# A change to a kernel

A Trainium2 kernel in raw Bass. Each change is traced through the code before it is run; then its result is given, and at the end why.

## The inputs

From the reference program:

~~~python
D_MODEL = 1024
BATCH = 1
SEQ = 256
DEPTH = 4
N_MIXERS = 3
N_FOX_LAYERS = (DEPTH + 2) // 3
N_HGRN_LAYERS = (DEPTH + 1) // 3
N_CONV_LAYERS = DEPTH // 3
FOX_HEADS = 16
FOX_HEAD_DIM = D_MODEL // FOX_HEADS
FOX_BLOCK = 128
FOX_IN_WIDTH = 3 * D_MODEL + FOX_HEADS
FORGET_BIAS_INIT = 1.0
HGRN_EXPAND = 128
HGRN_HEADS = D_MODEL // HGRN_EXPAND
HGRN_KEY_DIM = HGRN_EXPAND
HGRN_VAL_DIM = D_MODEL // HGRN_HEADS
HGRN_KEY_WIDTH = HGRN_HEADS * HGRN_KEY_DIM
HGRN_VAL_WIDTH = HGRN_HEADS * HGRN_VAL_DIM
HGRN_IN_WIDTH = 2 * HGRN_KEY_WIDTH + 2 * HGRN_VAL_WIDTH
HGRN_CHUNK = 64
CONV_WIDTH = 3
N_GROUPS = 4
EXPERTS_PER_GROUP = 8
N_EXPERTS = N_GROUPS * EXPERTS_PER_GROUP
TOP_K = 2
EXPERT_DIM = 256
DEEPNORM_ALPHA = (2 * DEPTH) ** 0.25
DEEPNORM_BETA = (8 * DEPTH) ** -0.25
LN_EPS = 1e-5
RMS_EPS = 1e-6
kernel_name = 'hybrid_fox_hgrn2_shortconv_hmoe_deepnorm'
_drawn_inputs = setup_inputs
def setup_inputs(seed: int = 0) -> dict:
    key = jax.random.key(seed)
    ks = jax.random.split(key, 22)
    d = D_MODEL
    return {
        'x': _normal(ks[0], (BATCH, SEQ, d), 1.0),
        'ln_mix_g': 1.0 + _normal(ks[1], (DEPTH, d), 0.02),
        'ln_mix_b': _normal(ks[2], (DEPTH, d), 0.02),
        'ln_ffn_g': 1.0 + _normal(ks[3], (DEPTH, d), 0.02),
        'ln_ffn_b': _normal(ks[4], (DEPTH, d), 0.02),
        'fox_w_in': _normal(ks[5], (N_FOX_LAYERS, d, FOX_IN_WIDTH), d ** -0.5),
        'fox_b_f': FORGET_BIAS_INIT + _normal(ks[6], (N_FOX_LAYERS, FOX_HEADS), 0.1),
        'fox_w_out': _normal(ks[7], (N_FOX_LAYERS, d, d), d ** -0.5 * DEEPNORM_BETA),
        'hgrn_w_in': _normal(ks[8], (N_HGRN_LAYERS, d, HGRN_IN_WIDTH), d ** -0.5),
        'hgrn_lb_logits': _normal(ks[9], (DEPTH, HGRN_KEY_WIDTH), 0.1),
        'hgrn_norm_g': 1.0 + _normal(ks[10], (N_HGRN_LAYERS, HGRN_VAL_DIM), 0.02),
        'hgrn_w_out': _normal(ks[11], (N_HGRN_LAYERS, HGRN_VAL_WIDTH, d), HGRN_VAL_WIDTH ** -0.5 * DEEPNORM_BETA),
        'conv_w_in': _normal(ks[12], (N_CONV_LAYERS, d, 3 * d), d ** -0.5),
        'conv_w': _normal(ks[13], (N_CONV_LAYERS, CONV_WIDTH, d), CONV_WIDTH ** -0.5),
        'conv_w_out': _normal(ks[14], (N_CONV_LAYERS, d, d), d ** -0.5 * DEEPNORM_BETA),
        'moe_w_group': _normal(ks[15], (DEPTH, d, N_GROUPS), d ** -0.5),
        'moe_b_group': _normal(ks[16], (DEPTH, N_GROUPS), 0.01),
        'moe_w_expert': _normal(ks[17], (DEPTH, d, N_EXPERTS), d ** -0.5),
        'moe_b_expert': _normal(ks[18], (DEPTH, N_EXPERTS), 0.01),
        'moe_w_gate': _normal(ks[19], (DEPTH, N_EXPERTS, d, EXPERT_DIM), d ** -0.5),
        'moe_w_up': _normal(ks[20], (DEPTH, N_EXPERTS, d, EXPERT_DIM), d ** -0.5),
        'moe_w_down': _normal(ks[21], (DEPTH, N_EXPERTS, EXPERT_DIM, d), EXPERT_DIM ** -0.5 * DEEPNORM_BETA),
    }
def setup_inputs(seed=0):
    import zlib
    import numpy as np
    out = dict(_drawn_inputs(seed))
    spreads = {}
    factors = {'fox_b_f': 3.877,
     'hgrn_lb_logits': 6.402,
     'hgrn_norm_g': 7.12,
     'moe_b_group': 8.0,
     'moe_b_expert': 8.0}
    for name, (base, spread) in spreads.items():
        noise = np.random.default_rng([zlib.crc32(name.encode()), seed]).standard_normal(out[name].shape)
        drawn = base * np.exp(spread * noise) if base else spread * noise
        out[name] = __import__('jax').numpy.asarray(drawn.astype(out[name].dtype))
    for name, factor in factors.items():
        out[name] = (out[name] * factor).astype(out[name].dtype)
    return out
~~~

## The kernel

This version passes the check below. Parts that the changes do not touch are left out, as marked.

~~~python
import math
from contextlib import ExitStack
import numpy as np
import concourse.bass as bass
from concourse import mybir
F32 = mybir.dt.float32
I32 = mybir.dt.int32
ACT = mybir.ActivationFunctionType
ALU = mybir.AluOpType
AX = mybir.AxisListType.X
P = 128
D = 1024
KD = D // P
T = 256
TC = T // P
DEPTH = 4
HEADS, HD = 16, 64
# ... lines 18 to 23 left out
HB = 512
NH = D // HB
LN_EPS, RMS_EPS = 1e-5, 1e-6
ALPHA = float((2 * DEPTH) ** 0.25)
BIG = 1e30
QE = 4
W = P // QE
# ... lines 31 to 35 left out
UNIT = 4096
RING = 6
EARLY = 5
# ... lines 39 to 43 left out
KINDS = [layer % 3 for layer in range(DEPTH)]
# ... lines 45 to 54 left out
    e0, e1, e2, e3, e4, last = range(RING, SLOTS)
# ... lines 56 to 103 left out
SHARED = KD * T + MIXER_TABLES + KD * (NG + NE)
MOE_SCRATCH = UNIT - SHARED
EARLY_AT = 4944
O_AT = 10240
TABLES_AT = EARLY_AT + EARLY * UNIT - TABLES.shape[1]
AHEAD = 3
LAG, HELD = 4, 5
# ... lines 111 to 117 stand in the diff
    def __init__(self):
        self.no, self.bank, self.drains = {}, {}, {}
        self.of = {"A": 0, "V": 0}
        self.user, self.before = {}, {}
    def add(self, key, bank, drainers):
        self.no[key] = len(self.no) + 1
        self.bank[key], self.drains[key] = bank, []
        for d in drainers:
            self.of[d] += 1
            self.drains[key].append((d, self.of[d]))
        self.before[key] = self.user.get(bank)
        self.user[bank] = key
    def mark(self, name, banks):
        self.before[name] = [self.user[b] for b in banks if b in self.user]
# ... lines 132 to 135 left out
def plan():
# ... lines 137 to 139 left out
        turn[0] += 1
        return base + turn[0] % n
    def transposed_x(j):
# ... lines 143 to 150 stand in the diff
            f.add(("xT", 2 * l, 0, half), 1 + half, X_DRAINS(2 * l, 0, half))
        f.add(("out", l, 4), OUT_BANKS[4], "V")
        for half in range(2):
            f.add(("xT", 2 * l, 1, half), (3, 0)[half], X_DRAINS(2 * l, 1, half))
# ... lines 155 to 161 left out
    for l in range(DEPTH):
        kind = KINDS[l]
        if kind == 0:
            for name, drainer in (("q", "A"), ("k", "V")):
# ... lines 166 to 222 left out
FILLS = plan()
def build(nc, a, out):
    with ExitStack() as ctx:
        def sb(name, shape, dt=F32):
            return ctx.enter_context(nc.sbuf_tensor(name, shape, dt))
        def sem(name):
            return ctx.enter_context(nc.semaphore(name))
# ... lines 230 to 234 left out
        work = memory[:, SHARED:]
# ... lines 236 to 239 left out
        psum = ctx.enter_context(nc.psum_tensor("psum", [P, 8, HB], F32))
# ... lines 241 to 246 left out
        alpha_i, causal, iota, rev, join = (table(n) for n in ("alpha", "causal", "iota", "rev", "join"))
        def region(t, at, shape):
            n = int(np.prod(shape))
            v = t[:, at:at + n]
            if len(shape) == 1:
                return v
            names = "abcd"[:len(shape)]
            spec = f"p ({' '.join(names)}) -> p {' '.join(names)}"
            return v.rearrange(spec, **{k: s for k, s in zip(names[:-1], shape[:-1])})
        xT = region(memory, 0, [KD, T])
# ... lines 257 to 265 left out
        wf = region(work, EARLY_AT - KD * W, [KD, W])
        f_parts = region(extra, 608, [T])
        bf = region(small, 176, [HEADS])
        fox_sums = region(work, O_AT + 608, [4, KD // 2, P])
# ... lines 270 to 274 left out
        fox_parts = region(work, EARLY_AT + (EARLY - 2) * UNIT, [2, KD // 2, HB])
        out_sums = {k: region(work, 0 if k == 2 else 2048, [4, KD // 2, P]) for k in range(3)}
        out_parts = {0: region(work, EARLY_AT + (EARLY - 1) * UNIT, [2, KD // 2, HB]),
                     1: region(extra, 0, [2, KD // 2, HB]),
                     2: region(work, EARLY_AT + UNIT, [2, KD // 2, HB])}
        hgrn_sums = region(extra, 7168, [4, KD // 2, P])
        g45 = region(extra, 9216, [HH, T // 8, 2])
        g3 = region(extra, 9728, [HH, T // 8, 2])
        g23 = region(extra, 10240, [HH, T // 8])
# ... lines 284 to 289 stand in the diff
        i_sb = region(work, 6144, [TC, D])
        sg_sb = region(work, 8192, [TC, D])
        lbs = region(work, O_AT, [2, D])
        lb_diag = region(work, 6144, [KD, P])
        tables = region(work, TABLES_AT, [TABLES.shape[1]])
# ... lines 295 to 304 left out
        bT = region(work, 0, [KD, T])
# ... lines 306 to 347 left out
        const_in, b_in, w_r_in, wf_in, taps_in, lb_in, cum_in, norm_in = (
            sem(n) for n in ("const_in", "b_in", "w_r_in", "wf_in", "taps_in", "lb_in", "cum_in", "norm_in"))
        x_in = [sem(f"x_in{c}") for c in range(TC)]
        affine_in, last_in, tables_in, spans_in, soon_in = (sem(n) for n in ("affine_in", "last_in", "tables_in", "spans_in", "soon_in"))
        unit_in = [sem(f"unit_in{s}") for s in range(SLOTS)]
        part_in, half_in = [sem(f"part_in{s}") for s in range(1, PARTS)], sem("half_in")
        unit_used, half_ready = sem("unit_used"), sem("half_ready")
        columns_used, columns_ready = sem("columns_used"), sem("columns_ready")
        pair_gathered, pair_ready = sem("pair_gathered"), sem("pair_ready")
        bank_filled = sem("bank_filled")
        drained_by = {"A": sem("drained_act"), "V": sem("drained_dve")}
        x_ready, z_ready = [sem(f"x_ready{c}") for c in range(TC)], sem("z_ready")
        nmr_ready, last_ready = sem("nmr_ready"), sem("last_ready")
        var_ready, seed_ready = sem("var_ready"), sem("seed_ready")
        ones_set = sem("ones_set")
        residual_made = sem("residual_made")
        dve_step, act_step = sem("dve_step"), sem("act_step")
        lfz_ready, lfe_ready, lf_ready = sem("lfz_ready"), sem("lfe_ready"), sem("lf_ready")
# ... lines 366 to 371 stand in the diff
            sem(n) for n in ("sg_ready", "qd_ready", "kd_ready", "ssq_ready", "on_ready"))
        ssqe_ready, rms_seed = sem("ssqe_ready"), sem("rms_seed")
        on_soon, pool_step = sem("on_soon"), sem("pool_step")
        odd_ready, level_picked = sem("odd_ready"), sem("level_picked")
        products_made, two_ready = sem("products_made"), sem("two_ready")
        pad_set, y_conv = sem("pad_set"), sem("y_conv")
        dge_ready, ege_ready, picked_ready, most_ready = (sem(n) for n in ("dge_ready", "ege_ready", "picked_ready", "most_ready"))
        rank_ready = sem("rank_ready")
        MOE = ("sel_ready", "gathered", "xw_ready", "silu_ready", "h_ready", "hT_filled", "hT_ready",
               "y0_ready", "y1_ready", "sel_made")
        first = {n: sem(f"{n}_1") for n in MOE}
        more = {n: sem(f"{n}_n") for n in MOE + ("combined", "shifted")}
        first["unit_used"], more["unit_used"] = unit_used, sem("unit_used_n")
        more_in = [sem(f"more_in{s}") for s in range(RING)]
        out_written = sem("out_written")
        def spare(sems):
            return FREE if sems is more else 0
        def filled(key):
            return bank_filled, FILLS.no[key]
        def drained(key, part=-1):
            engine, count = FILLS.drains[key][part]
            return drained_by[engine], count
        def nmr_count(j, c):
            return 3 * (j // 2) + (c + 1 if j % 2 == 0 else TC + 1)
        def bank(key, n=HB, at=0):
            return psum[:, FILLS.bank[key], at:at + n]
# ... lines 398 to 406 left out
        def mix_used(l, m):
            kind = KINDS[l]
# ... lines 409 to 503 left out
        def _(pool):
# ... lines 505 to 515 left out
            def load_last_affine():
                l = DEPTH - 1
                pool.wait_ge(*moe_used(l, [v for v in range(NQ * QU) if SLOT_OF["moe", l, v] == RING][-1]))
                for g, name in enumerate(("ln_ffn_g", "ln_ffn_b")):
                    pool.dma_start(affine[:, g, :], a[name][l].partition_broadcast(P)).then_inc(last_in, 16)
            steps = [0]
            def step(ins):
                steps[0] += 1
                ins.then_inc(pool_step, 1)
                pool.wait_ge(pool_step, steps[0])
            def norm_soon(l):
# ... lines 527 to 535 left out
                pool.wait_ge(*drained(("pv", l, SOON - 1)))
                for c in range(TC):
                    o = o_sb[:, c, 0:SOON * HK].rearrange("p (h v) -> p h v", v=HK)
                    nc.gpsimd.tensor_tensor(o, o, rms[:, c, 0:SOON].unsqueeze(2).to_broadcast([P, SOON, HK]), ALU.mult).then_inc(on_soon, 1)
            pool.dma_start(affine_t[:].rearrange("p j g k -> p (j g k)"), a["affine"]).then_inc(affine_in, 16)
            for l in range(DEPTH):
                kind, j = KINDS[l], KINDS[:l].count(KINDS[l])
                if kind == 0 and l == 0:
                    forget_loads(j)
                if l == 0:
                    pool.wait_ge(part_in[-1], 16)
# ... lines 547 to 552 stand in the diff
                    pool.wait_ge(x_ready[1], 4 * l)
                if kind == 0:
                    if l:
                        forget_loads(j)
                    nc.gpsimd.memset(qa[64:66, :, :], 1.0).then_inc(ones_set, 1)
                    pool.wait_ge(*drained(("fparts", l)))
                    nc.gpsimd.memset(ka[64:66, :, :], 1.0).then_inc(ones_set, 1)
                    pool.wait_ge(ones_set, 2 * (j + 1))
                    pool.wait_ge(*drained(("cum", l)))
                    pool.dma_start(qa[65:66, :, :], cum[0:HEADS, 1:2, :]).then_inc(cum_in, 16)
                    pool.dma_start(ka[64:65, :, :], cum[0:HEADS, 0:1, :]).then_inc(cum_in, 16)
                    for h in range(HEADS):
                        pool.wait_ge(rsum_ready, j * HEADS + h + 1)
                        for c, cols in enumerate((slice(0, P), slice(P, 3 * P))):
                            e = sm[:, h % HELD, cols]
                            ins = nc.gpsimd.tensor_tensor(e, e, rsum[:, h % 4, c:c + 1].to_broadcast([P, cols.stop - cols.start]), ALU.mult)
# ... lines 569 to 600 left out
        def _(pe):
# ... lines 602 to 604 left out
            def free(key):
                before = FILLS.before[key]
                for b in before if isinstance(before, list) else [before] if before else []:
                    for part in range(len(FILLS.drains[b])):
                        pe.wait_ge(*drained(b, part))
# ... lines 610 to 617 left out
            def x_transposes(j, c, half):
                if j < 0:
                    pe.wait_ge(x_in[c], 16)
                else:
                    pe.wait_ge(x_ready[c], 2 * j + (2 if c and j % 2 == 0 else half + 1))
                transposes(("xT", j, c, half), [x[:, c, (4 * half + i) * P:(4 * half + i + 1) * P] for i in range(4)])
# ... lines 624 to 643 left out
            def seven_products(l, n, name, sums, parts, between=None):
                left, right = (slot("mix", l, n + h).rearrange("p (k c) -> p k c", k=KD) for h in range(NH))
                low, high = slice(0, KD // 2), slice(KD // 2, KD)
# ... lines 647 to 653 left out
                for p, at, _ in PRODUCTS:
# ... lines 655 to 657 left out
                    free(key)
# ... lines 659 to 664 left out
                    for k in range(KD // 2):
                        if n == 0 and p in (1, 2):
                            wait_xT(2 * l - 1, 0, (KD // 2) * (p - 1) + k)
                        last = nc.tensor.matmul(bank(key), tokens[:, k, :], weights[:, k, :],
                                                start=(k == 0 and p not in (6, 7, 3)), stop=(k == KD // 2 - 1), skip_group_check=True)
                    last.then_inc(bank_filled, 1)
            def residual(chunks=range(TC)):
                for c in chunks:
                    for k in range(KD):
# ... lines 674 to 685 stand in the diff
                low, high = slice(0, KD // 2), slice(KD // 2, KD)
                sums, parts = out_sums[KINDS[l]], out_parts[KINDS[l]]
                part_count, sum_count = 4 * l, 4 * SUMS.index(("out", l))
                def product(p, tokens, weights, begins, halfway=None):
                    for k in range(KD // 2):
                        if halfway and k >= KD // 2 - 2:
                            halfway(k - (KD // 2 - 2))
                        if p in (1, 2):
                            lhs_wait(KD // 2 * (p - 1) + k)
                        last = nc.tensor.matmul(bank(("out", l, p)), tokens[:, k, :], weights[:, k, :],
                                                start=(begins and k == 0), stop=(k == KD // 2 - 1), skip_group_check=True)
                    last.then_inc(bank_filled, 1)
                pe.wait_ge(*landed("mix", l, n))
                free(("out", l, 1))
# ... lines 700 to 716 stand in the diff
                free(("out", l, 7))
# ... lines 718 to 724 stand in the diff
                for m in range(2):
                    weights_unit(l, m, "q", 2 * m)
                key = ("fparts", l)
                free(key)
                pe.wait_ge(wf_in, 32 * (j + 1))
                for r in range(KD // QE):
                    for e in range(QE):
                        last = nc.tensor.matmul(psum[W * e:W * (e + 1), FILLS.bank[key], 0:T], wf[:, QE * r + e, :], xT[:, QE * r + e, :],
                                                start=(r == 0), stop=(r == KD // QE - 1))
                last.then_inc(bank_filled, 1)
                weights_unit(l, 2, "k", 0)
                key = ("f", l)
                free(key)
                pe.wait_ge(*drained(("fparts", l)))
# ... lines 739 to 741 left out
                last.then_inc(bank_filled, 1)
# ... lines 743 to 749 left out
                nc.tensor.matmul(psum[0:HEADS, FILLS.bank[key], P:T], lf[:, 1, :], tri,
                                 start=False, stop=True).then_inc(bank_filled, 1)
# ... lines 752 to 764 left out
                for h in range(AHEAD, HEADS + LAG + 2):
                    if h < HEADS:
                        scores(h)
                    if LAG <= h < HEADS + LAG:
                        g = h - LAG
                        key = ("PT", l, g)
                        free(key)
# ... lines 772 to 774 left out
                        last.then_inc(bank_filled, 1)
                    if h >= LAG + 3 and h % 2:
                        pair = (h - LAG - 1) // 2 - 1
                        key = ("O", l, pair)
                        free(key)
                        if pair == 0:
                            pe.wait_ge(*drained(("v", l, 3)))
                        for g in (2 * pair, 2 * pair + 1):
                            pe.wait_ge(*drained(("PT", l, g)))
                        for keys in range(TC):
                            for s in range(2):
                                g = 2 * pair + s
                                to = psum[s * HD:(s + 1) * HD, FILLS.bank[key], keys * P:T]
# ... lines 788 to 799 stand in the diff
                pe.wait_ge(diag_ready, 1)
                pe.wait_ge(tables_in, 16 * (l + 1))
                for h in range(NH):
                    free(("lb", l, h))
                    nc.tensor.matmul(bank(("lb", l, h)), ones, lb_diag.rearrange("p m k -> p (m k)")[:, h * HB:(h + 1) * HB],
                                     start=True, stop=True).then_inc(bank_filled, 1)
# ... lines 806 to 814 left out
                pe.wait_ge(*drained(("q", l, 3)))
                pe.wait_ge(log_ready, 4)
                pe.wait_ge(spans_in, 16)
                for h in range(HH + 2):
                    if h < HH:
                        lfh = [fg[:, c, h * P:(h + 1) * P] for c in range(TC)]
                        for c in range(TC):
                            key = ("E", l, h, c)
                            free(key)
                            nc.tensor.matmul(bank(key), lfh[c], spans[:, 0:HB], start=True, stop=True).then_inc(bank_filled, 1)
# ... lines 825 to 828 left out
                    if 1 <= h <= HH:
# ... lines 830 to 836 left out
                        for c in range(TC):
# ... lines 838 to 851 left out
                            last.then_inc(bank_filled, 1)
# ... lines 853 to 857 left out
                        last.then_inc(bank_filled, 1)
                    if h >= 2:
                        g = h - 2
                        key = ("pv", l, g)
                        free(key)
                        if g == 0:
                            pe.wait_ge(*drained(("i", l, 3)))
                        pe.wait_ge(*drained(("X", l, g)))
                        pe.wait_ge(*drained(("dg", l, g)))
# ... lines 867 to 869 left out
                        nc.tensor.matmul(bank(key, P, P), scT[:, g % 2, 1, :], ih[1],
                                         start=False, stop=True).then_inc(bank_filled, 1)
                    if h == HH:
# ... lines 873 to 883 stand in the diff
                output_projection(l, oT, lambda k: pe.wait_ge(*drained(("oT", l, 0, k // 4))) if k % 4 == 0 else None, last_heads)
            def convolution(l):
# ... lines 886 to 896 stand in the diff
                    for c in range(TC):
                        last = nc.tensor.matmul(psum[:, to, (at + i) * P:(at + i + 1) * P], x[:, c, k * P:(k + 1) * P], sel[:, par, c, :],
                                                start=(c == 0), stop=(c == TC - 1))
# ... lines 900 to 908 left out
            def quad(sems, n, par, slots, ahead, last_quad, first_quad=False):
                pe.wait_ge(sems["h_ready"], n + FREE)
                for u in range(GU):
# ... lines 912 to 920 left out
                    for kk in range(KD // GU):
                        k = u * (KD // GU) + kk
                        for e in range(QE):
                            rows = slice(W * e, W * (e + 1))
# ... lines 925 to 944 left out
                def down(h):
# ... lines 946 to 949 left out
                    for j in range(FC):
                        for e in range(QE):
                            rows = slice(W * e, W * (e + 1))
# ... lines 953 to 964 left out
                def down_columns(b):
                    w = slots[GU + 1][0].rearrange("p (b j e c) -> p b e j c", b=2, e=QE, j=FC)
                    for j in range(FC):
                        for e in range(QE):
                            rows = slice(W * e, W * (e + 1))
# ... lines 970 to 1060 left out
        def _(act):
            steps = [0]
            def step(ins):
                steps[0] += 1
                ins.then_inc(act_step, 1)
                act.wait_ge(act_step, steps[0])
            def drain(key, dst, src, func=ACT.Copy, **kw):
                act.wait_ge(*filled(key))
                nc.scalar.activation(dst, src, func, **kw).then_inc(drained_by["A"], 1)
            def scaled(j, k, dst, src):
                return nc.scalar.activation(dst, src, ACT.Identity, scale=affine_t[:, j, 0, k:k + 1], bias=affine_t[:, j, 1, k:k + 1])
            def x_drains(j, chunks):
                for c in chunks:
                    for half in range(2):
# ... lines 1075 to 1078 left out
                        if X_DRAINS(j, c, half) == "AA":
                            act.wait_ge(*filled(key))
                            for i in range(4):
                                ins = scaled(j, 4 * half + i, xT[:, 4 * half + i, c * P:(c + 1) * P], bank(key, P, i * P))
                                if i % 2:
                                    ins.then_inc(drained_by["A"], 1)
            def o_drains(l, parts):
                for c, half in parts:
                    key = ("oT", l, c, half)
                    drain(key, oT[:, 4 * half:4 * half + 4, c * P:(c + 1) * P], bank(key).rearrange("p (k t) -> p k t", k=4))
            def seven_drains(name, l, to, products=(1, 6, 5, 7)):
                for p in products:
                    h, c = {1: (0, 0), 6: (1, 0), 5: (1, 1), 7: (0, 1)}[p]
                    drain((name, l, p), to[:, c, h * HB:(h + 1) * HB], bank((name, l, p)))
            def gate_blocks(name, l, to, func):
                for (h, c), p in zip(JOINED, (2, 4, 4, 3)):
                    act.wait_ge(*drained((name, l, p)))
                    block = to[:, c, h * HB:(h + 1) * HB]
                    nc.scalar.activation(block, block, func).then_inc(gate_ready, 1)
            def inverse_roots(of, mid, to, ready, n, done, **kw):
                act.wait_ge(ready, n)
                step(nc.scalar.activation(mid, of, ACT.Ln, **kw))
                nc.scalar.activation(to, mid, ACT.Exp, scale=-0.5).then_inc(done, 1)
            def root(j, c):
                inverse_roots(mv[:, c, 1:2], lnv[:, c:c + 1], rstd[:, c:c + 1], var_ready, TC * j + c + 1, seed_ready, bias=ln_eps)
            def normalised(j, c, halves):
                act.wait_ge(nmr_ready, nmr_count(j, c))
                for h in halves:
# ... lines 1107 to 1120 stand in the diff
                normalised(2 * l, 1, [0])
                x_drains(2 * l, [1])
            def norm(j):
# ... lines 1124 to 1128 left out
            def attention(l, j):
                for m in range(4):
# ... lines 1131 to 1136 left out
                    ins.then_inc(drained_by["A"], 1)
# ... lines 1138 to 1157 left out
                for h in range(AHEAD, HEADS + LAG):
                    if h >= LAG and h % 2 == 0:
# ... lines 1160 to 1162 left out
                        drain(("PT", l, g), pT[:, g % 4, :], bank(("PT", l, g), 3 * P))
                    if h < HEADS:
                        weigh(h)
            def hgrn(l):
# ... lines 1167 to 1169 left out
                for h in range(NH):
# ... lines 1171 to 1173 left out
                    nc.scalar.activation(lbs[:, 0, cols], bank(key), ACT.Copy).then_inc(drained_by["A"], 1)
                for m in range(4):
                    drain(("q", l, m), qT[:, 2 * m:2 * m + 2, :], bank(("q", l, m)).rearrange("p (m t) -> p m t", m=2))
                for c in range(TC):
                    for half in range(2):
                        key = ("kT", l, c, half)
                        act.wait_ge(*filled(key))
                        heads, tokens = slice(4 * half, 4 * half + 4), slice(c * P, (c + 1) * P)
                        gates = bank(key).rearrange("p (k t) -> p k t", k=4)
                        nc.scalar.activation(fT[:, heads, tokens], gates, ACT.Copy)
# ... lines 1184 to 1189 stand in the diff
                seven_drains("i", l, i_sb, [6, 5, 7])
                nc.scalar.preload_act_table_set("natural_log_exp_and_others")
                for h in range(HH + 2):
                    if h < HH:
                        for c in range(TC):
                            key = ("E", l, h, c)
                            drain(key, qk[:, h % 2, c, 0:4, :], bank(key).rearrange("p (i t) -> p i t", i=4), ACT.Exp)
                        key = ("E", l, h, 2)
                        drain(key, qk[:, h % 2, :, CROSS, :], bank(key, T).rearrange("p (c t) -> p c t", c=TC), ACT.Exp)
                    if 1 <= h <= HH:
                        drain(("X", l, h - 1), scT[:, (h - 1) % 2, 2, :], bank(("X", l, h - 1), P))
# ... lines 1201 to 1285 left out
        def _(dve):
            v = nc.vector
            steps = [0]
            def step(ins):
                steps[0] += 1
                ins.then_inc(dve_step, 1)
                dve.wait_ge(dve_step, steps[0])
# ... lines 1293 to 1313 left out
                v.tensor_copy(oT[:, 4:8, P:T], bank(key).rearrange("p (k t) -> p k t", k=4)).then_inc(drained_by["V"], 1)
# ... lines 1315 to 1319 left out
            def norm(j, lhs=None):
# ... lines 1321 to 1337 left out
                def normalised(c, halves=range(NH)):
                    for h in halves:
                        v.tensor_scalar(x[:, c, h * HB:(h + 1) * HB], z[c][h], mv[:, c, 0:1], rstd[:, c:c + 1],
                                        ALU.subtract, ALU.mult).then_inc(x_ready[c], 1)
# ... lines 1342 to 1364 left out
                    normalised(1)
                    if j < 2 * DEPTH - 1:
                        x_drains(j, [1])
# ... lines 1368 to 1401 stand in the diff
                x11, x12, x21, x22 = (tokens[:, half, c * P:(c + 1) * P] for c in range(TC) for half in (low, high))
                s1, s2, s3, s4 = (sums[:, i] for i in range(4))
                v.tensor_tensor(s1, x21, x22, ALU.add).then_inc(sums_ready, 1)
# ... lines 1405 to 1408 left out
            def input_sums(l, sums):
                for c in range(TC):
                    for half in range(2):
                        dve.wait_ge(*drained(("xT", 2 * l - 1, c, half)))
                return token_sums(l, "in", xT, sums)
# ... lines 1414 to 1416 left out
            def blocks(l, n):
                left, right = (slot("mix", l, n + h).rearrange("p (k c) -> p k c", k=KD) for h in range(NH))
# ... lines 1419 to 1437 left out
            def joined(name, l, to, products):
                at = lambda h, c: to[:, c, h * HB:(h + 1) * HB]
                for p in products:
                    key = (name, l, p)
                    h, c, copied = {2: (0, 0, 1), 4: (0, 1, 7), 3: (1, 0, 6)}[p]
                    dve.wait_ge(*drained((name, l, copied)))
                    if p == 4:
                        dve.wait_ge(*drained((name, l, 5)))
                        v.tensor_tensor(at(1, 1), at(1, 1), at(0, 1), ALU.add)
                    dve.wait_ge(*filled(key))
                    v.tensor_tensor(at(h, c), at(h, c), bank(key), ALU.add).then_inc(drained_by["V"], 1)
            def k_drain(l, m):
                key = ("k", l, m)
                dve.wait_ge(*filled(key))
                for s in range(2):
                    ins = v.tensor_copy(ka[0:HD, 4 * m + s:4 * m + s + 3:2, :],
                                        psum[HD * s:HD * (s + 1), FILLS.bank[key], :].rearrange("p (m t) -> p m t", m=2))
# ... lines 1455 to 1460 stand in the diff
                weight_sums(l, 4, "v", fox_parts, (1, 2, 3))
                for m in range(2):
                    k_drain(l, m)
# ... lines 1464 to 1466 left out
                v.tensor_tensor(lf_z, bank(key, TC * HEADS).rearrange("p (c h) -> p c h", c=TC),
                                bf.unsqueeze(1).to_broadcast([P, TC, HEADS]), ALU.add).then_inc(drained_by["V"], 1)
                dve.wait_ge(*drained(key))
# ... lines 1470 to 1480 left out
                v.tensor_scalar(cum[0:HEADS, 1, :], c16, -1.0, None, ALU.mult).then_inc(drained_by["V"], 1)
# ... lines 1482 to 1495 left out
                        v.tensor_copy(pT[:, g % 4, :], bank(key, 3 * P)).then_inc(drained_by["V"], 1)
# ... lines 1497 to 1500 left out
                        v.tensor_copy(oT[:, pair, :], bank(key, T)).then_inc(drained_by["V"], 1)
# ... lines 1502 to 1525 left out
            def hgrn(l):
# ... lines 1527 to 1531 left out
                v.tensor_tensor(lb_diag.rearrange("p k m -> p (k m)").rearrange("p (m k) -> p m k", k=KD),
                                over(ident, KD), lb_v.unsqueeze(1).to_broadcast([P, P, KD]),
                                ALU.mult).then_inc(diag_ready, 1)
                joined("fg", l, fg, (4, 3))
                for i, (h, c) in enumerate(JOINED):
                    f, cols = fg[:, c, h * HB:(h + 1) * HB], slice(h * HB, (h + 1) * HB)
                    dve.wait_ge(gate_ready, i + 1)
# ... lines 1539 to 1544 stand in the diff
                for c in range(TC):
                    for half in range(2):
                        dve.wait_ge(*drained(("kT", l, c, half)))
# ... lines 1548 to 1558 left out
                for i, (h, c) in enumerate(JOINED):
                    g = sg_sb[:, c, h * HB:(h + 1) * HB].rearrange("p (h v) -> p h v", v=HK)
                    dve.wait_ge(gate_ready, 5 + i)
                    v.tensor_tensor(g, g, norm_g.unsqueeze(1).to_broadcast([P, 4, HK]), ALU.mult).then_inc(sg_ready, 1)
# ... lines 1563 to 1565 left out
                for h in range(HH + 2):
# ... lines 1567 to 1591 left out
                    if 1 <= h <= HH:
                        g = h - 1
                        to = scT[:, g % 2, 0:TC, :]
# ... lines 1595 to 1599 left out
                        for i in range(1, NM):
# ... lines 1601 to 1604 left out
                            else:
                                ins.then_inc(drained_by["V"], TC)
                        dve.wait_ge(*drained(("sc", l, g, TC - 1)))
                        dve.wait_ge(*filled(("dg", l, g)))
                        v.copy_predicated(to, both(ident.bitcast(I32)), bank(("dg", l, g), T).rearrange("p (c t) -> p c t", c=TC)).then_inc(drained_by["V"], 1)
                    if h == HH + 1:
                        weight_sums(l, IN_UNITS[1], "out", out_parts[1], (1,))
                    if h >= 2:
# ... lines 1613 to 1617 left out
                        v.tensor_tensor(o_sb[:, :, cols], bank(key, T).rearrange("p (c v) -> p c v", c=TC),
                                        sg_sb[:, :, cols], ALU.mult).then_inc(drained_by["V"], 1)
                dve.wait_ge(*drained(key))
# ... lines 1621 to 1625 left out
                refine(y, val, tmp)
                for c in range(TC):
                    o = o_sb[:, c, SOON * HK:].rearrange("p (h v) -> p h v", v=HK)
                    v.tensor_tensor(o, o, over(rms[:, c, late], HK), ALU.mult).then_inc(on_ready, 1)
                weight_sums(l, IN_UNITS[1], "out", out_parts[1], (2,))
                o_drains(l)
                for c in range(TC):
# ... lines 1633 to 1638 stand in the diff
                for m in range(4):
                    key = ("h", l, m)
                    two = slice(2 * m, 2 * m + 2)
                    dve.wait_ge(*drained(("c", l, m)))
                    dve.wait_ge(*filled(key))
                    v.tensor_tensor(zT[:, two, CW - 1:PADT], bank(key).rearrange("p (m t) -> p m t", m=2),
                                    zT[:, two, CW - 1:PADT],
                                    ALU.mult).then_inc(drained_by["V"], 1)
                    dve.wait_ge(*drained(key))
# ... lines 1648 to 1694 left out
                v.tensor_reduce(cmax, bank(key, NE, 2 * NE), AX, ALU.max).then_inc(drained_by["V"], 1)
# ... lines 1696 to 1771 left out
def packed(inputs):
# ... lines 1773 to 1775 left out
    for l in range(DEPTH):
        kind, j = KINDS[l], KINDS[:l].count(KINDS[l])
# ... lines 1778 to 1794 left out
def packed_affine(inputs):
    rows = [[inputs[f"ln_{sub}_{name}"][l] for name in "gb"] for l in range(DEPTH) for sub in ("mix", "ffn")]
# ... lines 1797 to 1813 left out
~~~

## The check

Each version is built for the chip and then run in the instruction-level simulator with its race detector on. The run must end, and the outputs must be finite and agree with the reference within bounds. A version can fail by a data race, a semaphore race, a deadlock, NaN or inf, wrong values, a read of memory that it has not written, or a refusal by the build. The simulator fills memory that was never written with NaN and refuses most reads of bytes that still belong to an earlier tile.

## Change 1, to the kernel above

~~~diff
--- before.py
+++ after.py
@@ -111,7 +111,7 @@
 SOON = 6
 PRODUCTS = ((1, "x", "A"), (2, "w", "V"), (6, "x", "A"), (5, "z", "A"), (4, "v", "V"), (7, "x", "A"), (3, "z", "V"))
 JOINED = [(0, 0), (1, 1), (0, 1), (1, 0)]
-OUT_BANKS = {1: 0, 2: 4, 6: 0, 5: 5, "r": 7, 3: 5, 7: 0, 4: 6}
+OUT_BANKS = {1: 0, 2: 4, 6: 0, 5: 5, 3: 5, 7: 0, 4: 6}
 SEVEN = [("v", 0), ("fg", 1), ("g", 1), ("i", 1), ("v", 3)]
 SUMS = [("in", 0), ("out", 0), ("in", 1), ("out", 1), ("out", 2), ("in", 3), ("out", 3)]
 class Fills:
@@ -143,8 +143,8 @@
         for c, half in X_ORDER(j):
             f.add(("xT", j, c, half), rot(4), X_DRAINS(j, c, half))
     def out(l, between=lambda: None):
-        for p in (1, 2, 6, 5, "r", 3, 7):
-            f.add(("out", l, p), OUT_BANKS[p], "V" if p in (2, "r", 3) else "A")
+        for p in (1, 2, 6, 5, 3, 7):
+            f.add(("out", l, p), OUT_BANKS[p], "V")
             if p == 1:
                 between()
         for half in range(2):
@@ -284,6 +284,7 @@
         hgrn_parts = region(extra, 0, [2, KD // 2, HB])
         oT = region(work, 0, [KD, T])
         affine = region(work, EARLY_AT, [2, D])
+        rows = {0: region(work, EARLY_AT + (EARLY - 1) * UNIT, [2, D]), 1: region(work, 8192, [2, D]), 2: region(work, 6400, [2, D])}
         qT = region(work, 0, [HH, T])
         kT = region(work, 2048, [HH, T])
         fg = region(work, 4096, [TC, D])
@@ -366,6 +367,7 @@
         p_ready, rsum_ready, p_normal = sem("p_ready"), sem("rsum_ready"), sem("p_normal")
         sums_ready, parts_ready, gate_ready = sem("sums_ready"), sem("parts_ready"), sem("gate_ready")
         out_parts_ready = sem("out_parts_ready")
+        rows_in, carried = sem("rows_in"), sem("carried")
         fg_ready, log_ready = sem("fg_ready"), sem("log_ready")
         lbx_ready, lbe_ready, diag_ready = sem("lbx_ready"), sem("lbe_ready"), sem("diag_ready")
         sg_ready, qd_ready, kd_ready, ssq_ready, on_ready = (
@@ -547,6 +549,8 @@
                     small_loads()
                 if l:
                     pool.wait_ge(*moe_used(l - 1, NQ * QU - 1))
+                    for g, name in enumerate(("ln_ffn_g", "ln_ffn_b")):
+                        pool.dma_start(rows[kind][:, g, :], a[name][l - 1].partition_broadcast(P)).then_inc(rows_in, 16)
                 pool.dma_start(w_router[:, :, 0:NG], a["moe_w_group"][l].rearrange("(k p) c -> p k c", p=P)).then_inc(w_r_in, 16)
                 pool.dma_start(w_router[:, :, NG:], a["moe_w_expert"][l].rearrange("(k p) c -> p k c", p=P)).then_inc(w_r_in, 16)
                 if l:
@@ -674,12 +678,6 @@
                         last = nc.tensor.matmul(psum[:, 4 + NH * c + k // 4, k % 4 * P:(k % 4 + 1) * P], xT[:, k, c * P:(c + 1) * P], alpha_i,
                                                 start=(k % 4 == 0), stop=False, skip_group_check=True)
                 return last
-            def out_residual(l, p, c, h, start=True):
-                for i in range(KD // 2):
-                    k = KD // 2 * h + i
-                    last = nc.tensor.matmul(bank(("out", l, p), P, i * P), xT[:, k, c * P:(c + 1) * P], alpha_i,
-                                            start=start and i == 0, stop=(p == "r" and i == KD // 2 - 1), skip_group_check=True)
-                return last
             def output_projection(l, lhs, lhs_wait, between=None):
                 n = IN_UNITS[KINDS[l]]
                 left, right = (slot("mix", l, n + h).rearrange("p (k c) -> p k c", k=KD) for h in range(NH))
@@ -700,17 +698,15 @@
                 product(1, lhs[:, low, 0:P], left[:, low], True)
                 if between:
                     between()
-                product(2, lhs[:, high, 0:P], left[:, high], False)
+                free(("out", l, 2))
+                product(2, lhs[:, high, 0:P], left[:, high], True)
                 pe.wait_ge(sums_ready, sum_count + 2)
                 pe.wait_ge(out_parts_ready, part_count + 2)
                 free(("out", l, 6))
                 product(6, sums[:, 1], parts[:, 1], False)
                 free(("out", l, 5))
                 product(5, sums[:, 0], parts[:, 0], True)
-                free(("out", l, "r"))
-                out_residual(l, "r", 1, 1).then_inc(bank_filled, 1)
                 free(("out", l, 3))
-                out_residual(l, 3, 0, 1, False)
                 pe.wait_ge(*landed("mix", l, n + 1))
                 pe.wait_ge(sums_ready, sum_count + 4)
                 product(3, sums[:, 3], right[:, high], False)
@@ -718,7 +714,8 @@
                 pe.wait_ge(out_parts_ready, part_count + 3)
                 product(7, sums[:, 2], right[:, low], False)
                 pe.wait_ge(out_parts_ready, part_count + 4)
-                product(4, lhs[:, high, P:T], left[:, high], False, lambda half: x_transposes(2 * l, 0, half))
+                free(("out", l, 4))
+                product(4, lhs[:, high, P:T], left[:, high], True, lambda half: x_transposes(2 * l, 0, half))
             def o_transposes(l, c, half):
                 transposes(("oT", l, c, half), [o_sb[:, c, (4 * half + i) * P:(4 * half + i + 1) * P] for i in range(4)])
             def attention(l, j):
@@ -788,12 +785,6 @@
                                 last = nc.tensor.matmul(to, v_sb[:, keys, g * HD:(g + 1) * HD], pT[:, g % 4, keys * T:keys * P + T],
                                                         start=(keys == 0), stop=(keys == TC - 1), skip_group_check=True)
                         last.then_inc(bank_filled, 1)
-                    if h == HEADS + 1:
-                        free(("out", l, 2))
-                        out_residual(l, 2, 0, 0)
-                    if h == HEADS + 3:
-                        free(("out", l, 4))
-                        out_residual(l, 4, 1, 0)
                 output_projection(l, oT, lambda k: pe.wait_ge(*drained(("O", l, k))))
             def hgrn(l):
                 seven_products(l, 0, "fg", hgrn_sums, hgrn_parts)
@@ -873,11 +864,7 @@
                         for c in range(TC):
                             pe.wait_ge(on_soon, c + 1)
                             o_transposes(l, c, 0)
-                        free(("out", l, 2))
-                        out_residual(l, 2, 0, 0)
                 def last_heads():
-                    free(("out", l, 4))
-                    out_residual(l, 4, 1, 0)
                     for c in range(TC):
                         pe.wait_ge(on_ready, c + 1)
                         o_transposes(l, c, 1)
@@ -886,11 +873,7 @@
                 for i, name in enumerate("bch"):
                     for m in range(2):
                         weights_unit(l, 2 * i + m, name, 2 * m)
-                free(("out", l, 2))
                 pe.wait_ge(tables_in, 16 * (l + 1))
-                out_residual(l, 2, 0, 0)
-                free(("out", l, 4))
-                out_residual(l, 4, 1, 0)
                 output_projection(l, yT, lambda k: pe.wait_ge(y_conv, k // 2 + 1) if k % 2 == 0 else None)
             def gather_blocks(par, blocks, to, at=0):
                 for i, k in enumerate(blocks):
@@ -1107,14 +1090,8 @@
                     to = x[:, c, h * HB:(h + 1) * HB]
                     nc.scalar.activation(to, psum[:, 4 + NH * c + h, :] if j % 2 else to, ACT.Identity,
                                          scale=rstd[:, c:c + 1], bias=nmr[:, c:c + 1]).then_inc(x_ready[c], 1)
-            def out_drain(l, p):
-                h, c = {1: (0, 0), 6: (1, 0), 5: (1, 1), 7: (0, 1)}[p]
-                drain(("out", l, p), x[:, c, h * HB:(h + 1) * HB], bank(("out", l, p)))
             def norm_in_turn(l):
-                for p in (1, 6, 5):
-                    out_drain(l, p)
                 root(2 * l, 0)
-                out_drain(l, 7)
                 normalised(2 * l, 0, range(NH))
                 x_drains(2 * l, [0])
                 root(2 * l, 1)
@@ -1184,6 +1161,7 @@
                         nc.scalar.activation(kT[:, heads, tokens], gates, ACT.Copy, scale=-1.0, bias=1.0).then_inc(drained_by["A"], 1)
                         f = fg[:, c, half * HB:(half + 1) * HB]
                         nc.scalar.activation(f, f, ACT.Ln).then_inc(log_ready, 1)
+                act.wait_ge(carried, l + 1)
                 seven_drains("g", l, sg_sb)
                 seven_drains("i", l, i_sb, [1])
                 gate_blocks("g", l, sg_sb, ACT.Silu)
@@ -1368,34 +1346,54 @@
                 else:
                     l, sums = j // 2, out_sums[KINDS[j // 2]]
                     in_width = IN_UNITS[KINDS[l]]
-                    def added(c, h, p, copied):
-                        dve.wait_ge(*drained(("out", l, copied)))
+                    def added(c, h, p, drains=True):
                         dve.wait_ge(*filled(("out", l, p)))
-                        v.tensor_tensor(z[c][h], z[c][h], bank(("out", l, p)), ALU.add).then_inc(drained_by["V"], 1)
-                        dve.wait_ge(*drained(("out", l, p)))
+                        ins = v.tensor_tensor(z[c][h], z[c][h], bank(("out", l, p)), ALU.add)
+                        if drains:
+                            ins.then_inc(drained_by["V"], 1)
+                            dve.wait_ge(*drained(("out", l, p)))
+                        else:
+                            step(ins)
+                    dve.wait_ge(carried, l + 1)
                     later_sums(*token_sums(l, "out", lhs, sums))
                     if KINDS[l] < 2:
                         weight_sums(l, in_width, "out", out_parts[KINDS[l]], (3,))
-                    added(0, 0, 2, 1)
+                    added(0, 0, 1)
+                    added(0, 0, 2)
                     v.bn_stats(stats[:, 0, 0, :], z[0][0])
                     weight_sums(l, in_width, "out", out_parts[KINDS[l]], (4,))
-                    added(1, 1, "r", 5)
-                    added(0, 1, 3, 6)
+                    added(0, 1, 6)
+                    added(1, 1, 5)
+                    added(0, 1, 3)
                     step(v.bn_stats(stats[:, 0, 1, :], z[0][1]))
                     aggregate(0)
                     root(0)
                     shift(0)
-                    dve.wait_ge(*drained(("out", l, 7)))
-                    step(v.tensor_tensor(z[1][1], z[1][1], z[1][0], ALU.add))
+                    added(1, 1, 7, False)
+                    added(1, 0, 7)
                     v.bn_stats(stats[:, 1, 1, :], z[1][1])
                     x_drains(j, [0])
-                    added(1, 0, 4, 7)
+                    added(1, 0, 4)
                     step(v.bn_stats(stats[:, 1, 0, :], z[1][0]))
                     aggregate(1)
                     root(1)
                     shift(1)
                     normalised(1, [1])
                     x_drains(j, [1])
+            def carry(l):
+                if l:
+                    dve.wait_ge(rows_in, 32 * l)
+                for c in range(TC):
+                    for half in range(2):
+                        dve.wait_ge(*filled(("xT", 2 * l - 1, c, half)))
+                if l:
+                    dve.wait_ge(x_ready[0], 4 * l)
+                    dve.wait_ge(x_ready[1], 4 * l)
+                    g, b = (rows[KINDS[l]][:, i, :].unsqueeze(1).to_broadcast([P, TC, D]) for i in range(2))
+                    step(v.scalar_tensor_tensor(out=x[:], in0=x[:], scalar=ALPHA, in1=g, op0=ALU.mult, op1=ALU.mult))
+                    v.scalar_tensor_tensor(out=x[:], in0=b, scalar=ALPHA, in1=x[:], op0=ALU.mult, op1=ALU.add).then_inc(carried, 1)
+                else:
+                    v.tensor_scalar(x[:], x[:], ALPHA, None, ALU.mult).then_inc(carried, 1)
             low, high = slice(0, KD // 2), slice(KD // 2, KD)
             def token_sums(l, of, tokens, sums):
                 count = 4 * SUMS.index((of, l))
@@ -1455,6 +1453,7 @@
                 ins.then_inc(drained_by["V"], 1)
             def attention(l, j):
                 later_sums(*input_sums(l, fox_sums))
+                carry(l)
                 key = ("fparts", l)
                 dve.wait_ge(*filled(key))
                 v.tensor_copy(f_parts, bank(key, T)).then_inc(drained_by["V"], 1)
@@ -1539,6 +1538,7 @@
                     dve.wait_ge(*drained(("lb", l, h)))
                     step(v.tensor_tensor(f, f, lbs[:, 1, cols], ALU.mult))
                     v.tensor_tensor(f, f, lbs[:, 0, cols], ALU.add).then_inc(fg_ready, 1)
+                carry(l)
                 weight_sums(l, 4, "g", hgrn_parts, (1, 2, 3))
                 joined("g", l, sg_sb, [2])
                 weight_sums(l, 4, "g", hgrn_parts, (4,))
@@ -1633,6 +1633,7 @@
                     for half in range(2):
                         dve.wait_ge(*drained(("oT", l, c, half)))
             def convolution(l):
+                carry(l)
                 weight_sums(l, IN_UNITS[2], "out", out_parts[2], (1, 2, 3))
                 dve.wait_ge(taps_in, 16 * CW)
                 dve.wait_ge(pad_set, 1)
~~~

### Trace

1. The diff, in order.
 - `OUT_BANKS` loses `"r"` (bank 7).
 - `plan().out` drops `"r"` and gives every product 1, 2, 6, 5, 3, 7 the drainer "V". Products 1, 6, 5 and 7 were "A" before.
 - New `rows` views in `work`: 2048 words at 21328, 8192 or 6400 by kind.
 - New semaphores `rows_in` and `carried`.
 - Pool loads `ln_ffn_g/b` of layer l-1 into `rows[kind]`.
 - PE loses `out_residual` and all its calls. `free` for 2 and 4 moves next to the products, which now start their groups.
 - ACT loses `out_drain`, and in hgrn waits on `carried`.
 - DVE `norm` adds every product straight into z. New `carry(l)` is called in attention, hgrn and convolution.

2. The new residual arithmetic. The old one put `alpha_i` times xT into PSUM. For l=0, `v.tensor_scalar(x[:], x[:], ALPHA, ...)` gives the same quantity. For l>0, x holds normalised values and xT has gain and bias applied. The first instruction gives x·ALPHA·g and the second b·ALPHA + x. Both values agree with the old residual. `step` orders the two instructions, as the Vector page requires for a same-engine read after write.

3. Can `carry` overwrite x before PE has read it? It waits `filled(("xT", 2*l-1, c, half))` for all four transposes, and for l>0 also `x_ready[c] >= 4*l`. Two increments per norm and chunk, two norms per layer, give 4 at layer 1, 8 at layer 2 and 12 at layer 3. `rows_in` gets 32 per layer from l=1, so 32, 64, 96 match `32 * l`. For l=0 no rows are read. These waits hold.

4. `rows` placement. Kind 1 covers 8192..10239, exactly `sg_sb`. ACT's first write there follows `act.wait_ge(carried, l + 1)`, and `joined("g", ...)` comes after `carry` on DVE. Kind 0 at l=3 covers 21328..23375, the first half of `out_parts[0]`, whose sums DVE writes later than `carry`. Kind 2 covers 6400..8447, below `out_parts[2]` at 9040. Other tenants, and the slot loads around them, are in lines left out. Pool does wait for `moe_used(l - 1, NQ * QU - 1)` before the load.

5. PSUM groups. Products 6 and 7 continue bank 0 after 1, with `begins` False. Product 3 continues bank 5 after 5. Product 2 now begins bank 4 and product 4 begins bank 6, each with True. With `first_mm` the bank's bits are cleared and the data overwritten, so the missing residual seed leaves no stale sum. `free` precedes each of them.

6. DVE additions. Old destinations in (h, c) were 1:(0,0), 6:(1,0), 5:(1,1), 7:(0,1). New calls in (c, h) are `added(0,0,1)`, `added(0,1,6)`, `added(1,1,5)`, `added(1,0,7)`. They match. Old code added `z[1][0]` holding product 7 into `z[1][1]`; new code adds bank 7's product directly, with `step` and no drain count, then drains once by `added(1,0,7)`. One SBUF and one PSUM input is legal for VectorE. Product 3 goes onto (0,1) and 4 onto (1,0), as before.

7. Do DVE's increments come in the order of the numbers that `plan` gives? `Fills.add` does `self.of[d] += 1`, so V numbers follow plan order. For attention the tail is 1, 2, 6, 5, 3, 7, xT chunk 0, 4, xT chunk 1. DVE in `norm` adds 1, 2, 6, 5, 3, 7, then `x_drains(j, [0])`, then 4, then `x_drains(j, [1])`. The O drains come before 1 on both sides. Layer 0 agrees. PE's `free(("out", l, 6))` needs product 1 drained by DVE, and DVE reaches it after `carried`, `later_sums` and one weight sum, none of which shows a need for product 6.

8. Now hgrn at l=1, where `between` is not empty. `plan` has `f.add(("out", l, p), ...)` and then `if p == 1: between()`. On PE, `product(1, ...)` is followed by `between()`, which is `last_heads`, and that issues `o_transposes(l, c, 1)` for both chunks. `filled` uses one counter `bank_filled` in plan order, so the keys `("oT", 1, c, 1)` must be numbered after `("out", 1, 1)`.

9. Who drains those? The DVE line `v.tensor_copy(oT[:, 4:8, P:T], bank(key)...).then_inc(drained_by["V"], 1)` is chunk 1, half 1. Its key therefore has a V number after that of `("out", 1, 1)`. Let N be V's count before product 1. Product 1, now "V", takes N+1, and `("oT", 1, 1, 1)` takes at least N+2. Before the change product 1 was "A" and took no V number.

10. DVE's real order in `hgrn(1)`: pv drains, root and scaling of late heads, `weight_sums(..., (2,))`, `o_drains(l)`, then for c and half `dve.wait_ge(*drained(("oT", l, c, half)))`. Only afterwards does `norm` run `added(0, 0, 1)`. So while DVE sits at the wait for (1,1), product 1's V increment has not happened. Every other V drain numbered up to it has run at most once, so the semaphore is one short of the wanted value.

11. Can anything else supply the missing one? The printed ACT code increments `drained_by["A"]`; Pool and PE do not increment V. The V increment of product 1 stands behind the wait on DVE's own queue, which is strict FIFO. With example numbers: N=100, oT(1,1) alone in `between` for V, wanted 102, reached 101. If DVE drained more of the `between` keys, both numbers would rise alike.

12. The others then stop. PE goes on to `free(("out", 1, 6))`, which needs V at product 1's number. The oT increment may meet that wait wrongly, since the shifted number would let PE write bank 0 while product 1 is unread. That overwrites product 1 in the same accumulation chain but does not touch the V count. PE later stops because `sums_ready` and `out_parts_ready` need DVE's work in `norm`. ACT waits in `root(2 * l, 0)` on `var_ready`, also from DVE. Layer 2 has no visible `between` and is never reached.

13. Weighing. The residual algebra, bank starts and row loads hold on the printed lines. The certain fault is the renumbering of product 1 to V in front of the oT drain that DVE does first. It stops DVE on itself in layer 1 on every schedule. The early pass of `free(("out", 1, 6))` is a secondary danger: PE's product 6 first needs `sums_ready` at `sum_count + 2`, which comes from DVE's `token_sums` in `norm`, behind the blocked wait, so that write cannot occur. The forecast is a hang.

Verdict before the run: it deadlocks (chance of passing: 4 in 100).

### Result

The version deadlocked.

~~~text
DeadlockException: Deadlock detected!
simulate(): machine quiescent with 17 timeline(s) still parked — deadlock:
  core 0 I-1074: parked on SemWait { wait: SyncWait { sync_type: semaphore, id: 131, ant_name: Some("unit_used"), wait_mode: sem_ge_imm, wait_value: Some(96), wait_reg: None }, receive_overhead_ns: 8 }
  core 0 I-291: parked on SemWait { wait: SyncWait { sync_type: semaphore, id: 137, ant_name: Some("bank_filled"), wait_mode: sem_ge_imm, wait_value: Some(182), wait_reg: None }, receive_overhead_ns: 0 }
  core 0 I-3282: parked on SemWait { wait: SyncWait { sync_type: semaphore, id: 157, ant_name: Some("sums_ready"), wait_mode: sem_ge_imm, wait_value: Some(14), wait_reg: None }, receive_overhead_ns: 12 }
  core 0 I-7571: parked on SemWait { wait: SyncWait { sync_type: semaphore, id: 145, ant_name: Some("var_ready"), wait_mode: sem_ge_imm, wait_value: Some(5), wait_reg: None }, receive_overhead_ns: 8 }
[cut]
~~~

## Why change 1 failed

Another version passed the same check. Against the failing version:

~~~diff
--- before.py
+++ after.py
@@ -1346,40 +1346,42 @@
                 else:
                     l, sums = j // 2, out_sums[KINDS[j // 2]]
                     in_width = IN_UNITS[KINDS[l]]
-                    def added(c, h, p, drains=True):
-                        dve.wait_ge(*filled(("out", l, p)))
-                        ins = v.tensor_tensor(z[c][h], z[c][h], bank(("out", l, p)), ALU.add)
-                        if drains:
-                            ins.then_inc(drained_by["V"], 1)
-                            dve.wait_ge(*drained(("out", l, p)))
-                        else:
-                            step(ins)
-                    dve.wait_ge(carried, l + 1)
                     later_sums(*token_sums(l, "out", lhs, sums))
                     if KINDS[l] < 2:
                         weight_sums(l, in_width, "out", out_parts[KINDS[l]], (3,))
-                    added(0, 0, 1)
-                    added(0, 0, 2)
+                    if KINDS[l] != 1:
+                        added(l, 0, 0, 1)
+                    added(l, 0, 0, 2)
                     v.bn_stats(stats[:, 0, 0, :], z[0][0])
                     weight_sums(l, in_width, "out", out_parts[KINDS[l]], (4,))
-                    added(0, 1, 6)
-                    added(1, 1, 5)
-                    added(0, 1, 3)
+                    added(l, 0, 1, 6)
+                    added(l, 1, 1, 5)
+                    added(l, 0, 1, 3)
                     step(v.bn_stats(stats[:, 0, 1, :], z[0][1]))
                     aggregate(0)
                     root(0)
                     shift(0)
-                    added(1, 1, 7, False)
-                    added(1, 0, 7)
+                    added(l, 1, 1, 7, False)
+                    added(l, 1, 0, 7)
                     v.bn_stats(stats[:, 1, 1, :], z[1][1])
                     x_drains(j, [0])
-                    added(1, 0, 4)
+                    added(l, 1, 0, 4)
                     step(v.bn_stats(stats[:, 1, 0, :], z[1][0]))
                     aggregate(1)
                     root(1)
                     shift(1)
                     normalised(1, [1])
                     x_drains(j, [1])
+            def added(l, c, h, p, drains=True):
+                to = x[:, c, h * HB:(h + 1) * HB]
+                dve.wait_ge(carried, l + 1)
+                dve.wait_ge(*filled(("out", l, p)))
+                ins = v.tensor_tensor(to, to, bank(("out", l, p)), ALU.add)
+                if drains:
+                    ins.then_inc(drained_by["V"], 1)
+                    dve.wait_ge(*drained(("out", l, p)))
+                else:
+                    step(ins)
             def carry(l):
                 if l:
                     dve.wait_ge(rows_in, 32 * l)
@@ -1628,6 +1630,7 @@
                     o = o_sb[:, c, SOON * HK:].rearrange("p (h v) -> p h v", v=HK)
                     v.tensor_tensor(o, o, over(rms[:, c, late], HK), ALU.mult).then_inc(on_ready, 1)
                 weight_sums(l, IN_UNITS[1], "out", out_parts[1], (2,))
+                added(l, 0, 0, 1)
                 o_drains(l)
                 for c in range(TC):
                     for half in range(2):
~~~

In layer 1 (hgrn) DVE waits for its own later increment. `plan` now gives product 1 the drainer "V" and adds it before `between()`, so `self.of[d] += 1` numbers it ahead of `("oT", 1, 1, 1)`. DVE drains that key (`v.tensor_copy(oT[:, 4:8, P:T], ...)`) in `o_drains(l)` and then runs `dve.wait_ge(*drained(("oT", l, c, half)))`. Product 1's increment comes only in `norm`, in `added(0, 0, 1)`, so the drained count stays one short for ever.

The message fits. PE stands at `sum_count + 2` = 4·3 + 2 = 14 on `sums_ready`, which `token_sums` in `norm` would supply. ACT stands in `root(2 * l, 0)` at `TC * j + c + 1` = 2·2 + 0 + 1 = 5 on `var_ready`. DVE's own parked line falls in the cut part, so its exact wait is likely rather than shown.

In the passing kernel product 1 was drained by "A" and took no V number. The repair calls `added(l, 0, 0, 1)` before `o_drains(l)` and skips it in `norm` for kind 1, so increments again follow the plan's numbers. That cures it. The rule is in the code: a cumulative count stands for the named drain only if the drains run in plan order. On a chip the same semaphore wait on DVE's in-order queue would hang too (not run).

The trace in hindsight. The forecast was right. Steps 8 to 11 decided it: the product takes N+1, the oT key N+2, and DVE reaches only N+1.

Step 6 is false in "adds bank 7's product directly": `OUT_BANKS` puts product 7 in bank 0; bank 7 belonged to "r".

Step 12 is false in "PE goes on to `free(("out", 1, 6))`": PE stops earlier, at `sums_ready` 14, as step 13 then says. The message confirms that, and so closes the doubt about an early write to bank 0 in this run. Step 12 is also false in "That overwrites product 1": product 6 is called with `begins` False, so it would add onto product 1 in bank 0. In the passing version the product 1 increment comes first, so that danger is absent.

Step 4 left other tenants of `rows` to left-out lines; the passing version keeps that placement.

To carry over. When a drain moves to another engine under one cumulative count per engine, list that engine's increments in program order for each layer kind, including work inserted by a `between` callback, and compare them with the planned numbers.
